# A change to a kernel

A Trainium2 kernel in raw Bass. Each change is traced through the code before it is run; then its result is given, and at the end why.

## The inputs

From the reference program:

~~~python
D_MODEL = 1024
BATCH = 1
SEQ = 512
DEPTH = 2
CHUNK = 64
N_META = 16
N_MIXERS = 2
D_FF = 4 * D_MODEL
EPS = 1e-6
M_HEADS = 8
M_DQK = D_MODEL // (2 * M_HEADS)
M_DV = D_MODEL // M_HEADS
M_QK = M_HEADS * M_DQK
M_V = M_HEADS * M_DV
M_IN = 2 * M_QK + 2 * M_V + 2 * M_HEADS
M_CHUNK = 64
A_HEADS = 8
A_DH = D_MODEL // (2 * A_HEADS)
A_DV = 2 * A_DH
Q_BLOCK = 128
SUBLN_EPS = 1e-5
N_MLSTM = (DEPTH + 1) // 2
N_DIFF = DEPTH // 2
kernel_name = "hybrid_mlstm_diffattn_stream_encoder"
_drawn_inputs = setup_inputs
def setup_inputs(seed: int = 0) -> dict:
    key = jax.random.key(seed)
    ks = jax.random.split(key, 16)
    nrm = jax.random.normal
    f32 = jnp.float32
    x = nrm(ks[0], (BATCH, SEQ, D_MODEL), f32)
    meta_tokens = nrm(ks[1], (N_META, D_MODEL), f32)
    norm_gains = 1.0 + 0.02 * nrm(ks[2], (DEPTH, 2, D_MODEL), f32)
    mlstm_w_in = nrm(ks[3], (N_MLSTM, D_MODEL, M_IN), f32) * D_MODEL ** -0.5
    ig_bias = 0.1 * nrm(ks[4], (N_MLSTM, M_HEADS), f32)
    fg_bias = jnp.linspace(3.0, 6.0, M_HEADS, dtype=f32)[None, :] + 0.1 * nrm(ks[5], (N_MLSTM, M_HEADS), f32)
    mlstm_b_gate = jnp.concatenate([ig_bias, fg_bias], axis=-1)
    mlstm_head_gain = 1.0 + 0.02 * nrm(ks[6], (N_MLSTM, M_V), f32)
    mlstm_w_out = nrm(ks[7], (N_MLSTM, M_V, D_MODEL), f32) * M_V ** -0.5
    diff_w_in = nrm(ks[8], (N_DIFF, D_MODEL, 3 * D_MODEL), f32) * D_MODEL ** -0.5
    diff_lambda = 0.1 * nrm(ks[9], (N_DIFF, 4, A_DH), f32)
    diff_head_gain = 1.0 + 0.02 * nrm(ks[10], (N_DIFF, A_HEADS * A_DV), f32)
    diff_w_out = nrm(ks[11], (N_DIFF, A_HEADS * A_DV, D_MODEL), f32) * (A_HEADS * A_DV) ** -0.5
    mlp_w_up = nrm(ks[12], (DEPTH, D_MODEL, D_FF), f32) * D_MODEL ** -0.5
    mlp_w_down = nrm(ks[13], (DEPTH, D_FF, D_MODEL), f32) * D_FF ** -0.5
    final_gain = 1.0 + 0.02 * nrm(ks[14], (D_MODEL,), f32)
    return {"x": x, "meta_tokens": meta_tokens, "norm_gains": norm_gains,
            "mlstm_w_in": mlstm_w_in, "mlstm_b_gate": mlstm_b_gate,
            "mlstm_head_gain": mlstm_head_gain, "mlstm_w_out": mlstm_w_out,
            "diff_w_in": diff_w_in, "diff_lambda": diff_lambda,
            "diff_head_gain": diff_head_gain, "diff_w_out": diff_w_out,
            "mlp_w_up": mlp_w_up, "mlp_w_down": mlp_w_down, "final_gain": final_gain}
def setup_inputs(seed=0):
    import zlib
    import numpy as np
    out = dict(_drawn_inputs(seed))
    spreads = {}
    factors = {'mlstm_head_gain': 5.08, 'diff_lambda': 8.0, 'diff_head_gain': 7.245, 'final_gain': 2.853}
    for name, (base, spread) in spreads.items():
        noise = np.random.default_rng([zlib.crc32(name.encode()), seed]).standard_normal(out[name].shape)
        drawn = base * np.exp(spread * noise) if base else spread * noise
        out[name] = __import__('jax').numpy.asarray(drawn.astype(out[name].dtype))
    for name, factor in factors.items():
        out[name] = (out[name] * factor).astype(out[name].dtype)
    return out
~~~

## The kernel

This version passes the check below. Parts that the changes do not touch are left out, as marked.

~~~python
from contextlib import ExitStack
import math
import concourse.bass as bass
from concourse import mybir
ALU = mybir.AluOpType
ACT = mybir.ActivationFunctionType
AX = mybir.AxisListType
F32 = mybir.dt.float32
F32R = mybir.dt.float32r
BF16 = mybir.dt.bfloat16
ds = bass.ds
P = 128
D = 1024
NMETA = 16
X = 512
T = NMETA + X
HALF = T // 2
CB = D // P
FF = 4096
GROUPS = FF // D
HEADS = 8
DQK = 64
GATE_COL = 3072
FG_ROW = 32
EPS = 1e-6
SUBLN_EPS = 1e-5
LAMBDA_INIT = 0.8 - 0.6 * math.exp(-0.3)
NEG = -1e30
SCORE_SCALE = DQK ** -0.5
NM_MAX = 28.0
RING = 4
RAW = 2
AHEAD = 2
MISSED = [(0, 0), (7, 6)]
U_IN0, U_OUT0, U_MLP0 = 0, 24, 32
U_IN1, U_OUT1, U_MLP1 = 96, 120, 128
U_END = 192
ALL = [(0, HALF), (HALF, HALF)]
SEQ = [(NMETA, X)]
B_NUM, B_DEN, B_TR, B_SUM = 4, 6, 4, 6
QSPLIT = 256
PIECES = [(0, 0, 256, 0, 0), (1, 128, 256, 0, 256),
          (0, 256, 528, 1, 0), (3, 384, 528, 1, 272),
          (1, 256, 528, 2, 0),
          (2, 256, 528, 3, 0), (4, 512, 528, 3, 272)]
DCOL = [sum(q[2] - q[1] for q in PIECES[:n]) for n in range(len(PIECES) + 1)]
DW = DCOL[-1]
D_FULL = DCOL[-2]
P_BANKS = [(0, 384, 0), (1, 416, 384), (2, 272, 800), (3, 272, 1072)]
DIAG = [(DCOL[0], 128), (DCOL[1], 128), (DCOL[5], 128), (DCOL[3], 128), (DCOL[6], 16)]
B_SC, B_TR1, B_PV1 = (2, 4), 6, 7
TILES0 = [(0, 128), (128, 128), (256, 128), (384, 128), (512, 16)]
TILES1 = [(16, 128), (144, 128), (272, 128), (400, 128), (0, 16)]
def wait(eng, sem, value):
    if not isinstance(value, int) or value > 0:
        eng.wait_ge(sem, value)
def heads_loop(eng, lead, step, tail=1):
    pairs = (HEADS - 1 - lead) // 2
    for h in range(-lead, 1):
        step(h, h % 2, h // 2)
    with eng.Fori(0, pairs) as i:
        step(i * 2 + 1, 1, i)
        step(i * 2 + 2, 0, i + 1)
    for h in range(2 * pairs + 1, HEADS + tail):
        step(h, h % 2, h // 2)
def exists(h):
    return not isinstance(h, int) or 0 <= h < HEADS
def program(nc, a, out):
    with ExitStack() as ctx:
        cursor = [(nc.sbuf_base + 63) // 64 * 64]
        limit = nc.sbuf_usable_end
        def place(name, shape, dt, where, end):
            size = 2 if dt == BF16 else 4
            for n in shape[1:]:
                size *= n
            size = (size + 31) // 32 * 32
            assert where[0] + size <= end, (name, where[0] + size - end)
            t = nc.alloc_sbuf_tensor_at(name, shape, dt, offset=where[0])
            where[0] += size
            return t
        def new(name, shape, dt=F32):
            return place(name, shape, dt, cursor, limit)
        h = new("h", [P, CB, T])
        y_at = cursor[0]
        yh = new("yh", [P, CB, T], F32R)
        yl = new("yl", [P, CB, T], F32R)
# ... lines 87 to 96 left out
        rb = new("rb", [P, T])
# ... lines 98 to 136 left out
        qf1 = place("qf1", [P, T], F32, w0, limit)
        kf1 = place("kf1", [P, T], F32, w0, limit)
        vf1 = place("vf1", [P, T], F32, w0, limit)
        qst = [[place(f"qst{par}{c}", [P, X], F32R, w0, limit) for c in range(2)] for par in range(2)]
        khs = [[place(f"khs{par}{c}", [P, T], F32R, w0, limit) for c in range(2)] for par in range(2)]
        kls = [[place(f"kls{par}{c}", [P, T], F32R, w0, limit) for c in range(2)] for par in range(2)]
# ... lines 143 to 154 left out
        ps = ctx.enter_context(nc.psum_tensor("ps", [P, 8, 512], F32))
        gate_rows = nc.dram_tensor("gate_rows", [2 * HEADS, T], F32).ap()
        def sem(name):
            return ctx.enter_context(nc.semaphore(name))
        def sems(names):
            return [sem(n) for n in names.split()]
# ... lines 161 to 167 left out
        split_hi, split_lo, unit_done, evac = sems("split_hi split_lo unit_done evac")
# ... lines 169 to 180 left out
        qhi_done, qlo_done, khi_done, klo_done, v_t1, vt_rd1, meta_t, meta_rd = sems(
            "qhi_done qlo_done khi_done klo_done v_t1 vt_rd1 meta_t meta_rd")
# ... lines 183 to 192 left out
        def columns(w, c0, n):
            return w.rearrange("(k p) m -> p k m", p=P)[:, :, ds(c0, n)]
        def halves(t):
            return t.rearrange("p (s n) -> p s n", s=2)
        def banks(u, spans):
            b = 2 * (u % 2)
            return ps[:, b:b + 2, 0:HALF] if len(spans) == 2 else ps[:, b, 0:X]
        def tokens(t, spans):
            return halves(t) if len(spans) == 2 else t[:, NMETA:T]
        block = ctx.enter_context(nc.Block())
        @block.sync
        def _(sp):
# ... lines 205 to 212 left out
            sp.dma_start(graw[:, :, :], columns(w_in0, GATE_COL, 16)).then_inc(small_in, 16)
            def load(slot, src, split=None):
                if split is not None:
                    sp.wait_ge(split_lo, split)
                sp.dma_start(raw[:, slot, :, :], src).then_inc(raw_in[slot], 16)
            def load_unit(slot, src, split):
                sp.wait_ge(split_lo, split)
                sp.dma_start(raw[:, slot // 2, :, P * (slot % 2):P * (slot % 2) + P], src).then_inc(unit_in[slot], 16)
            def quads(w, base, n):
                if base == 0:
                    for j in range(2):
                        load(j, columns(w, 256 * j, 256))
                with sp.Fori(1 if base == 0 else 0, n) as i:
                    for j in range(2):
                        load(j, columns(w, i * 512 + 256 * j, 256), i * 4 + (base + 2 * j - 2))
            def mlp(layer, base):
                up = a["mlp_w_up"][layer]
                down = a["mlp_w_down"][layer].rearrange("(g k p) m -> g p k m", k=CB, p=P)
                with sp.Fori(0, GROUPS) as g:
                    for j in range(4):
                        load(j % 2, columns(up, g * D + 256 * j, 256), g * 16 + (base + 2 * j - 2))
                    for j in range(4):
                        src = down[ds(g, 1), :, :, 256 * j:256 * j + 256].rearrange("g p k m -> p (g k) m")
                        load(j % 2, src, g * 16 + (base + 8 + 2 * j - 2))
# ... lines 237 to 253 left out
        def _(pool):
# ... lines 255 to 303 left out
            heads_loop(pool, 2, step0)
            pool.wait_ge(unit_done, U_IN1)
            pool.dma_start(lamv[:, :, :], a["diff_lambda"][0:1].broadcast_to([P, 4, DQK])).then_inc(lamv_in, 16)
            pool.wait_ge(z_ready, 2 * HEADS)
            pool.dma_start(gfin[:, :], a["final_gain"].rearrange("(o d) -> o d", o=1).broadcast_to([P, D])).then_inc(gfin_in, 16)
        @block.scalar
        def _(act):
            def copy(o, i, scale=1.0):
                return nc.scalar.activation(o, i, ACT.Copy, scale=scale)
            def split(u, k, layer):
                if isinstance(u, int) and u >= U_END:
                    return
                if k % 2 == 0:
                    missed = 16 * MISSED[layer][k // 2]
                    act.wait_ge(raw_in[k // 2], (u - k) * 4 + (16 - missed))
                wait(act, unit_done, u - RING + 1)
                copy(wh[:, k, :, :], raw[:, k // 2, :, P * (k % 2):P * (k % 2) + P]).then_inc(split_hi, 1)
            def split_unit(u, j, came):
                act.wait_ge(unit_in[j], came * 16)
                act.wait_ge(unit_done, u - 2)
                copy(wh[:, j, :, :], raw[:, j // 2, :, P * (j % 2):P * (j % 2) + P]).then_inc(split_hi, 1)
            def norm_prep(n, b, spans):
                t0 = spans[0][0]
                copy(yh[:, b, t0:T], h[:, b, t0:T], gains[:, 8 * n + b:8 * n + b + 1]).then_inc(yh_done, 1)
                wait(act, acc_done, 8 * n + b)
                nc.scalar.activation(abuf[:, t0:T], h[:, b, t0:T], ACT.Square).then_inc(sq_done, 1)
            def norm_factor(n, spans):
                act.wait_ge(sum_done, n + 1)
                src = ps[:, B_SUM:B_SUM + 2, 0:HALF] if len(spans) == 2 else ps[:, B_SUM, 0:X]
                nc.scalar.activation(tokens(rb[:, :], spans), src, ACT.Ln, bias=eps_d[:, 0:1], scale=1.0 / D).then_inc(ln_done, 1)
                act.wait_ge(ln_done, n + 1)
                nc.scalar.activation(tokens(rb[:, :], spans), tokens(rb[:, :], spans), ACT.Exp, scale=-0.5).then_inc(rb_ready, 1)
            def values_out(n, vt):
                act.wait_ge(v_t, n + 1)
                hd = n % HEADS
                copy(vt[:, 0:4, hd, :], ps[:, B_TR, :].rearrange("p (s e) -> p s e", e=P))
                copy(vt[0:16, 4, hd, :], ps[0:16, B_TR + 1, 0:P]).then_inc(vt_rd, 1)
            nc.scalar.preload_act_table_set("natural_log_exp_and_others")
            for u in range(AHEAD):
                split(u, u, 0)
            for c in range(CB):
                act.wait_ge(x_t, c + 1)
                copy(h[:, c, 0:NMETA], ps[:, 4 + c % 2, 0:NMETA]).then_inc(hm_rd, 1)
                if c == 0:
                    act.wait_ge(gain_rd, 1)
# ... lines 349 to 362 left out
            copy(ucol[:, 0:4, :], ps[:, B_SUM, 0:32].rearrange("p (s g) -> p s g", s=4))
            copy(ucol[0:16, 4, :], ps[0:16, B_SUM, 32:40]).then_inc(ucol_rd, 1)
            for k in range(8):
                split(U_IN0 + 8 + k + AHEAD, (k + AHEAD) % 4, 0)
# ... lines 367 to 372 left out
            for k in range(8):
                if k >= 2:
                    split(16 + k + AHEAD, (k + AHEAD) % 4, 0)
                act.wait_ge(evac, 16 + k + 1)
                nc.scalar.activation(osig[:, k, :], osig[:, k, :], ACT.Sigmoid).then_inc(sig_done, 1)
            for k in range(8):
                act.wait_ge(sig_done, k + 1)
                copy(osig[:, k, :], osig[:, k, :], gains[:, 32 + k:33 + k]).then_inc(og_done, 1)
            nc.scalar.preload_act_table_set("natural_log_exp_and_others")
            act.wait_ge(unit_done, U_OUT0)
            def step0(hd, par, pair):
                b0, b1 = 64 * par, 64 - 64 * par
                n2 = hd + 2
                if exists(n2):
# ... lines 387 to 390 left out
                    copy(qhs[par][b0:b0 + 64, :], q)
                    copy(qhs[par][b1:b1 + 64, :], q).then_inc(stack_hi, 1)
                if exists(hd + 1):
                    act.wait_ge(nrow_in[1 - par], pair * 16 + (32 if par else 16))
                    nc.scalar.activation(nmbc[1 - par][:, :], nmbc[1 - par][:, :], ACT.Exp, scale=2.0).then_inc(emn_done, 1)
                if exists(hd - 1):
# ... lines 397 to 405 left out
                if exists(hd - 1):
                    act.wait_ge(z_mul, hd)
                    copy(ah[:, ds(hd - 1, 1), :].rearrange("p o t -> p (o t)"), tbuf[:, :]).then_inc(zh_rd, 1)
                if exists(hd):
                    act.wait_ge(pv_done, hd + 1)
                    wait(act, zz_rd, hd)
                    wait(act, ssq_done, hd)
                    if isinstance(hd, int) and hd == 0:
                        act.wait_ge(evac, U_OUT0)
                    for b, t0, t1 in ((B_NUM, 0, QSPLIT), (B_NUM + 1, QSPLIT, T)):
                        copy(rb[:, t0:t1], ps[:, b, 0:t1 - t0])
# ... lines 417 to 422 left out
            def out_product(layer, base, n, spans):
                for k in range(8):
                    split(base + k + AHEAD, (k + AHEAD) % 4, layer)
                    act.wait_ge(h_ready, base_h(n) + k + 1)
                    norm_prep(n, k, spans)
            def base_h(n):
                return 8 * (n - 1)
            def up_units(layer, base, g_all, spans, factor=None):
                t0 = spans[0][0]
                for k in range(8):
                    split(base + (k + AHEAD), (k + AHEAD) % 4, layer)
                    if factor is not None and k == 0:
                        norm_factor(factor, spans)
                    act.wait_ge(relu_done, g_all * 8 + (k + 1))
                    nc.scalar.activation(abuf[:, t0:T], tbuf[:, t0:T], ACT.Square).then_inc(sqa_done, 1)
                    nc.scalar.activation(ah[:, k, t0:T], tbuf[:, t0:T], ACT.Square).then_inc(ah_done, 1)
            def mlp(layer, base, spans):
                g0 = 4 * layer
                up_units(layer, base, g0, spans, factor=2 * layer + 1)
                for k in range(8):
                    split(base + 8 + k + AHEAD, (k + AHEAD) % 4, layer)
                with act.Fori(1, GROUPS - 1) as g:
                    up_units(layer, g * 16 + base, g + g0, spans)
                    for k in range(8):
                        split(g * 16 + (base + 8 + k + AHEAD), (k + AHEAD) % 4, layer)
                last = base + 16 * (GROUPS - 1)
                up_units(layer, last, g0 + GROUPS - 1, spans)
                for k in range(8):
                    if layer == 0 and k >= 8 - AHEAD:
                        split_unit(U_IN1 + k + AHEAD - 8, k + AHEAD - 8, 1)
                    else:
                        split(last + 8 + k + AHEAD, (k + AHEAD) % 4, layer)
                    if layer == 0:
                        act.wait_ge(h_ready, base_h(2) + k + 1)
                        norm_prep(2, k, ALL)
# ... lines 458 to 461 left out
            nc.scalar.activation(lam[:, 2:4], lam[:, 0:2], ACT.Exp).then_inc(lam_act, 1)
            def scores(n, i, c):
                act.wait_ge(max_done[c], n + 1)
                if c == 0:
                    wait(act, attn_rd, n - 1)
                w = NMETA + P * (i + 1)
                b = B_SC[c]
                src = ps[:, b, 0:w] if i < 3 else ps[:, b:b + 2, 0:HALF]
                e = es[c][i % 2]
                dst = e[:, 0:w] if i < 3 else halves(e[:, :])
                nc.scalar.activation(dst, src, ACT.Exp, bias=stat[:, i % 2, c:c + 1],
                                     accum_out=stat[:, i % 2, 2 + c:3 + c]).then_inc(exp_done[c], 1)
            def turned(hd, n, i):
                act.wait_ge(at_t, n + 1)
                if i == 0:
                    wait(act, pv_done1, hd)
                copy(att[:, 0:i + 1, P * i:P * (i + 1)],
                     ps[:, B_TR1, 0:P * (i + 1)].rearrange("p (s t) -> p s t", t=P)).then_inc(at_rd, 1)
            def step1(hd, par, pair):
                n1 = hd + 1
                if exists(hd):
                    scores(hd * 4, 0, 0)
                    scores(hd * 4, 0, 1)
                if exists(n1):
                    split_unit(n1 * 3 + (U_IN1 + 2), 2, hd + 2)
                if exists(hd - 1):
                    turned(hd - 1, hd * 4 - 1, 3)
                if exists(hd):
                    act.wait_ge(v_t1, hd + 1)
                    copy(vth1[par][:, 0:4, :], ps[:, B_TR1, :].rearrange("p (s e) -> p s e", e=P))
                    copy(vth1[par][0:16, 4, :], ps[0:16, B_TR1 + 1, 0:P]).then_inc(vt_rd1, 1)
                if exists(hd - 1):
                    act.wait_ge(meta_t, hd)
                    copy(att_meta[:, :], ps[0:NMETA, B_TR1, :]).then_inc(meta_rd, 1)
                if exists(hd):
                    for c in range(2):
                        scores(hd * 4 + 1, 1, c)
                if exists(hd - 1):
                    act.wait_ge(pv_done1, hd)
                    wait(act, z_ready, hd + (HEADS - 1))
                    copy(zf[:, :], ps[:, B_PV1, :], gains[:, ds(hd + 39, 1)])
                    nc.scalar.activation(abuf[:, NMETA:T], ps[:, B_PV1, :], ACT.Square).then_inc(pv_rd1, 1)
                if exists(hd):
                    turned(hd, hd * 4, 0)
                if exists(n1):
                    act.wait_ge(evac, n1 * 3 + (U_IN1 + 1))
                    wait(act, sc_done[1], hd * 4)
                    for c in range(2):
                        b0 = 64 * c
                        last = copy(qst[1 - par][c][b0:b0 + 64, :], qf1[b0:b0 + 64, NMETA:T], SCORE_SCALE)
                    last.then_inc(qhi_done, 1)
                    split_unit(n1 * 3 + (U_IN1 + 3), 0, hd + 3)
                if exists(hd):
                    for c in range(2):
                        scores(hd * 4 + 2, 2, c)
                    turned(hd, hd * 4 + 1, 1)
                if exists(n1):
                    act.wait_ge(evac, n1 * 3 + (U_IN1 + 2))
                    for c in range(2):
                        k = kf1[64 * c:64 * c + 64, :]
                        copy(khs[1 - par][c][0:64, :], k)
                        last = copy(khs[1 - par][c][64:128, :], k)
                    last.then_inc(khi_done, 1)
                    split_unit(n1 * 3 + (U_IN1 + 4), 1, hd + 3)
                if exists(hd - 1):
                    act.wait_ge(ssq_done1, hd)
                    nc.scalar.activation(acc[:, NMETA:T], ps[:, B_PV1, :], ACT.Ln, bias=eps_s[:, 0:1]).then_inc(hln_done1, 1)
                    act.wait_ge(hln_done1, hd)
                    nc.scalar.activation(acc[:, NMETA:T], acc[:, NMETA:T], ACT.Exp, scale=-0.5).then_inc(rs_rd1, 1)
                if exists(hd):
                    for c in range(2):
                        scores(hd * 4 + 3, 3, c)
                    turned(hd, hd * 4 + 2, 2)
                if exists(hd - 1):
                    act.wait_ge(z_mul1, hd)
                    copy(ah[:, ds(hd - 1, 1), NMETA:T].rearrange("p o t -> p (o t)"), zf[:, :]).then_inc(zh_rd1, 1)
            heads_loop(act, 1, step1)
            act.wait_ge(unit_done, U_OUT1)
            out_product(1, U_OUT1, 3, SEQ)
            mlp(1, U_MLP1, SEQ)
            for i in range(4):
                act.wait_ge(out_t, i + 1)
                nc.scalar.activation(sqf[:, :].rearrange("p (b n) -> p b n", b=2), ps[:, 2 * i:2 * i + 2, :], ACT.Square,
                                     accum_out=lam[:, i:i + 1]).then_inc(fsq, 1)
                act.wait_ge(fsq, i + 1)
# ... lines 547 to 550 left out
        def _(dve):
            V = nc.vector
            def split(u, k):
                if isinstance(u, int) and u >= U_END:
                    return
                dve.wait_ge(split_hi, u + 1)
                V.tensor_tensor(wl[:, k, :, :], raw[:, k // 2, :, P * (k % 2):P * (k % 2) + P],
                                wh[:, k, :, :].bitcast(F32), ALU.subtract).then_inc(split_lo, 1)
            def norm_prep(n, b, spans):
                t0 = spans[0][0]
                dve.wait_ge(yh_done, 8 * n + b + 1)
                V.scalar_tensor_tensor(yl[:, b, t0:T], h[:, b, t0:T], gains[:, 8 * n + b:8 * n + b + 1],
                                       yh[:, b, t0:T].bitcast(F32), ALU.mult, ALU.subtract).then_inc(y_ready, 1)
                dve.wait_ge(sq_done, 8 * n + b + 1)
                if b == 0:
                    V.tensor_copy(acc[:, t0:T], abuf[:, t0:T]).then_inc(acc_done, 1)
                else:
                    dve.wait_ge(acc_done, 8 * n + b)
                    V.tensor_tensor(acc[:, t0:T], acc[:, t0:T], abuf[:, t0:T], ALU.add).then_inc(acc_done, 1)
            def scaled(u, k, spans, dest):
                dve.wait_ge(unit_done, u + 1)
                V.tensor_tensor(tokens(dest, spans), banks(k, spans), tokens(rb[:, :], spans), ALU.mult).then_inc(evac, 1)
            dve.wait_ge(gain_t, 1)
            V.tensor_copy(gains[:, :], ps[:, 7, 0:48]).then_inc(gain_rd, 1)
            dve.wait_ge(small_in, 6 * 16)
            dve.wait_ge(gw_zero, 2)
            V.tensor_copy(gwh[:, :, 0:HEADS], graw[:, :, 0:HEADS])
            V.tensor_copy(gwh[:, :, FG_ROW:FG_ROW + HEADS], graw[:, :, HEADS:2 * HEADS]).then_inc(gwh_done, 1)
            dve.wait_ge(gwh_done, 1)
            V.tensor_tensor(gwl[:, :, 0:HEADS], graw[:, :, 0:HEADS], gwh[:, :, 0:HEADS].bitcast(F32), ALU.subtract)
            V.tensor_tensor(gwl[:, :, FG_ROW:FG_ROW + HEADS], graw[:, :, HEADS:2 * HEADS],
                            gwh[:, :, FG_ROW:FG_ROW + HEADS].bitcast(F32), ALU.subtract).then_inc(gw_ready, 1)
            for u in range(AHEAD):
                split(u, u)
# ... lines 585 to 591 left out
            dve.wait_ge(gate_mm, 1)
            V.tensor_tensor(halves(gi[:, :]), ps[ig, 4:6, 0:HALF], halves(rb[ig, :]), ALU.mult).then_inc(gate_dve, 1)
            V.tensor_tensor(halves(gx[fg, :]), ps[fg, 4:6, 0:HALF], halves(rb[fg, :]), ALU.mult).then_inc(gate_dve, 1)
            dve.wait_ge(gate_dve, 1)
            V.tensor_scalar(gi[:, :], gi[:, :], bias_i[:, 0:1], None, ALU.add).then_inc(gate_dve, 1)
            dve.wait_ge(gate_dve, 2)
            V.tensor_scalar(gx[fg, :], gx[fg, :], bias_f[fg, 0:1], None, ALU.add).then_inc(gate_dve, 1)
            dve.wait_ge(gate_act, 3)
            V.scalar_tensor_tensor(glf[ig, :], gx[fg, :], 0.0, gln[fg, :], ALU.min, ALU.subtract).then_inc(gate_dve, 1)
            dve.wait_ge(gate_dve, 5)
            V.tensor_tensor_scan(gb[:, :], gone[ig, :], glf[ig, :], 0.0, ALU.mult, ALU.add).then_inc(gate_dve, 1)
            dve.wait_ge(gate_dve, 6)
            V.tensor_tensor(gu[:, :], gi[:, :], gb[:, :], ALU.subtract).then_inc(gate_dve, 1)
            dve.wait_ge(gate_dve, 7)
            V.tensor_tensor_scan(gm[:, :], gu[:, :], gu[:, :], 0.0, ALU.max, ALU.max).then_inc(gate_dve, 1)
            dve.wait_ge(gate_dve, 8)
            V.tensor_tensor(gnm[:, :], gb[:, :], gm[:, :], ALU.add).then_inc(gate_dve, 1)
            dve.wait_ge(gate_dve, 9)
            V.tensor_scalar(gnm[:, :], gnm[:, :], -1.0, NM_MAX, ALU.mult, ALU.min).then_inc(gate_dve, 1)
            def blk(t, j):
                return t[:, ds(j, 1), :].rearrange("p o t -> p (o t)")
# ... lines 613 to 624 left out
            def step0(hd, par, pair):
                b0, b1 = 64 * par, 64 - 64 * par
                n1, n2 = hd + 1, hd + 2
                if exists(n1):
# ... lines 629 to 634 left out
                    V.scalar_tensor_tensor(dm[0:16, D_FULL:DW], ps[0:16, 3, 272:288], SCORE_SCALE, dm[0:16, D_FULL:DW],
                                           ALU.mult, ALU.mult).then_inc(p_ready, 1)
                if exists(hd - 1):
                    dve.wait_ge(ssq_done, hd)
# ... lines 639 to 641 left out
                    V.scalar_tensor_tensor(acc[:, QSPLIT:T], acc[:, QSPLIT:T], EPS, ps[:, B_DEN + 1, 0:T - QSPLIT],
                                           ALU.mult, ALU.add).then_inc(t_rd, 1)
                if exists(n2):
                    dve.wait_ge(stack_hi, hd + 3)
# ... lines 646 to 648 left out
                    V.tensor_tensor(qls[par][b1:b1 + 64, :], q, qhs[par][b0:b0 + 64, :].bitcast(F32),
                                    ALU.subtract).then_inc(stack_lo, 1)
                    if isinstance(n2, int) and n2 < 2:
                        dve.wait_ge(ucol_rd, 1)
# ... lines 653 to 659 left out
                if exists(hd - 1):
                    dve.wait_ge(zz_rd, hd)
                    dve.wait_ge(rs_rd, hd)
                    V.tensor_tensor(tbuf[:, :], tbuf[:, :], acc[:, :], ALU.mult).then_inc(z_mul, 1)
                    dve.wait_ge(zh_rd, hd)
                    V.tensor_tensor(blk(al, hd - 1), tbuf[:, :], blk(ah, hd - 1).bitcast(F32), ALU.subtract).then_inc(z_ready, 1)
                if exists(hd):
                    dve.wait_ge(den_sq, hd + 1)
                    dve.wait_ge(emn_done, hd + 1)
                    V.tensor_tensor(acc[:, :], acc[:, :], nmbc[par][:, :], ALU.max).then_inc(x_rd, 1)
            heads_loop(dve, 2, step0)
            def residual(u, k, b, spans, ready=None):
                dve.wait_ge(unit_done, u + 1)
                ins = V.tensor_tensor(tokens(h[:, b, :], spans), banks(k, spans), tokens(h[:, b, :], spans), ALU.add)
                ins.then_inc(evac, 1)
                if ready is not None:
                    dve.wait_ge(evac, u + 1)
                    V.nop().then_inc(h_ready, 1)
            def out_product(base, n, spans):
                for k in range(8):
                    split(base + k + AHEAD, (k + AHEAD) % 4)
                    residual(base + k, k, k, spans, ready=n)
                    norm_prep(n, k, spans)
            def up_units(base, spans, g_all, factor=None):
                t0 = spans[0][0]
                for k in range(8):
# ... lines 686 to 689 left out
                    V.scalar_tensor_tensor(tokens(tbuf[:, :], spans), banks(k, spans), 0.0, tokens(rb[:, :], spans),
                                           ALU.max, ALU.mult).then_inc(evac, 1)
                    dve.wait_ge(evac, base + (k + 1))
                    V.nop().then_inc(relu_done, 1)
                    dve.wait_ge(ah_done, g_all * 8 + (k + 1))
                    V.tensor_tensor(al[:, k, t0:T], abuf[:, t0:T], ah[:, k, t0:T].bitcast(F32), ALU.subtract).then_inc(a_ready, 1)
            def down_units(base, spans):
                for k in range(8):
                    split(base + (k + AHEAD), (k + AHEAD) % 4)
                    residual(base + k, k, k, spans)
            def mlp(layer, base, spans):
                g0 = 4 * layer
                up_units(base, spans, g0, factor=2 * layer + 1)
                down_units(base + 8, spans)
                with dve.Fori(1, GROUPS - 1) as g:
                    up_units(g * 16 + base, spans, g + g0)
                    down_units(g * 16 + (base + 8), spans)
                last = base + 16 * (GROUPS - 1)
                up_units(last, spans, g0 + GROUPS - 1)
                for k in range(8):
                    split(last + 8 + k + AHEAD, (k + AHEAD) % 4)
                    residual(last + 8 + k, k, k, spans, ready=layer)
                    if layer == 0:
                        norm_prep(2, k, ALL)
# ... lines 714 to 717 left out
            V.tensor_tensor(lamv[:, 0, :], lamv[:, 0, :], lamv[:, 1, :], ALU.mult)
            V.tensor_tensor(lamv[:, 2, :], lamv[:, 2, :], lamv[:, 3, :], ALU.mult).then_inc(lam_dve, 1)
            dve.wait_ge(lam_dve, 1)
            V.tensor_reduce(lam[:, 0:2], lamv[:, :, :].rearrange("p (a b) d -> p a b d", b=2)[:, :, 0, :], AX.X, ALU.add).then_inc(lam_dve, 1)
            dve.wait_ge(lam_act, 1)
            V.scalar_tensor_tensor(lam[:, 4:5], lam[:, 3:4], -LAMBDA_INIT, lam[:, 2:3], ALU.add, ALU.subtract).then_inc(lam_dve, 1)
            V.tensor_scalar(gains[:, 40:48], gains[:, 40:48], 1.0 - LAMBDA_INIT, None, ALU.mult).then_inc(lam_dve, 1)
            dve.wait_ge(lam_dve, 4)
            def maxima(n, i):
                for c in range(2):
                    dve.wait_ge(sc_done[c], n + 1)
                    w = NMETA + P * (i + 1)
                    if i < 3:
                        V.tensor_reduce(stat[:, i % 2, c:c + 1], ps[:, B_SC[c], 0:w], AX.X, ALU.max,
                                        negate=True).then_inc(max_done[c], 1)
                    else:
                        V.tensor_reduce(stat[:, i % 2, c:c + 1], ps[:, B_SC[c]:B_SC[c] + 2, 0:HALF], AX.XY, ALU.max,
                                        negate=True).then_inc(max_done[c], 1)
            def weights(hd, n, i):
                w = NMETA + P * (i + 1)
                dve.wait_ge(exp_done[0], n + 1)
                dve.wait_ge(exp_done[1], n + 1)
                V.reciprocal(stat[:, i % 2, 4:6], stat[:, i % 2, 2:4]).then_inc(rden_rd, 1)
                dve.wait_ge(rden_rd, n + 1)
                V.tensor_scalar(stat[:, i % 2, 6:7], stat[:, i % 2, 5:6], lam[:, 4:5], None, ALU.mult).then_inc(nlam_rd, 1)
                dve.wait_ge(nlam_rd, n + 1)
                e = es[0][i % 2], es[1][i % 2]
                V.tensor_scalar(e[1][:, 0:w], e[1][:, 0:w], stat[:, i % 2, 6:7], None, ALU.mult).then_inc(e1_rd, 1)
                dve.wait_ge(e1_rd, n + 1)
                wait(dve, at_t, n - 3)
                if i == 0:
                    wait(dve, meta_t, hd)
                V.scalar_tensor_tensor(attn[:, i, 0:w], e[0][:, 0:w], stat[:, i % 2, 4:5], e[1][:, 0:w],
                                       ALU.mult, ALU.add).then_inc(attn_rd, 1)
            def step1(hd, par, pair):
                n1 = hd + 1
                if exists(hd):
                    wait(dve, v_t1, hd)
                    scaled(hd * 3 + (U_IN1 + 2), 0, ALL, vf1[:, :])
                    maxima(hd * 4, 0)
                    weights(hd, hd * 4, 0)
                if exists(n1):
                    split(n1 * 3 + (U_IN1 + 2), 2)
                if exists(hd):
                    maxima(hd * 4 + 1, 1)
                    weights(hd, hd * 4 + 1, 1)
                if exists(n1):
                    scaled(n1 * 3 + U_IN1, 0, SEQ, qf1[:, :])
                    split(n1 * 3 + (U_IN1 + 3), 0)
                    dve.wait_ge(qhi_done, n1 + 1)
                    for c in range(2):
                        b0, b1 = 64 * c, 64 - 64 * c
                        last = V.scalar_tensor_tensor(qst[1 - par][c][b1:b1 + 64, :], qf1[b0:b0 + 64, NMETA:T], SCORE_SCALE,
                                                      qst[1 - par][c][b0:b0 + 64, :].bitcast(F32), ALU.mult, ALU.subtract)
                    last.then_inc(qlo_done, 1)
                if exists(hd):
                    maxima(hd * 4 + 2, 2)
                    weights(hd, hd * 4 + 2, 2)
                if exists(n1):
                    scaled(n1 * 3 + (U_IN1 + 1), 0, ALL, kf1[:, :])
                    split(n1 * 3 + (U_IN1 + 4), 1)
                    dve.wait_ge(khi_done, n1 + 1)
                    for c in range(2):
                        b0 = 64 * c
                        for b in (0, 64):
                            last = V.tensor_tensor(kls[1 - par][c][b:b + 64, :], kf1[b0:b0 + 64, :],
                                                   khs[1 - par][c][b0:b0 + 64, :].bitcast(F32), ALU.subtract)
                    last.then_inc(klo_done, 1)
                if exists(hd):
                    maxima(hd * 4 + 3, 3)
                if exists(hd - 1):
                    dve.wait_ge(rs_rd1, hd)
                    V.tensor_tensor(zf[:, :], zf[:, :], acc[:, NMETA:T], ALU.mult).then_inc(z_mul1, 1)
                if exists(hd):
                    weights(hd, hd * 4 + 3, 3)
                if exists(hd - 1):
                    dve.wait_ge(zh_rd1, hd)
                    V.tensor_tensor(blk(al, hd - 1)[:, NMETA:T], zf[:, :], blk(ah, hd - 1)[:, NMETA:T].bitcast(F32),
                                    ALU.subtract).then_inc(z_ready, 1)
            heads_loop(dve, 1, step1)
            out_product(U_OUT1, 3, SEQ)
            mlp(1, U_MLP1, SEQ)
            dve.wait_ge(gfin_in, 16)
            for i in range(4):
                dve.wait_ge(frs, i + 1)
                V.scalar_tensor_tensor(fin[:, i, :].rearrange("p (b n) -> p b n", b=2), ps[:, 2 * i:2 * i + 2, :],
                                       lam[:, i:i + 1], gfin[:, :].rearrange("p (b n) -> p b n", b=2),
                                       ALU.mult, ALU.mult).then_inc(fmul, 1)
        @block.tensor
        def _(pe):
            mm = nc.tensor.matmul
            def blocks(u, slot, mh, ml, spans, bank, free, kb0=0, kb1=CB, block_wait=None):
                if kb0 == 0:
                    pe.wait_ge(split_lo, u + 1)
                    wait(pe, evac, free)
                for kb in range(kb0, kb1):
                    if block_wait is not None:
                        block_wait(kb)
                    for n, (w, m) in enumerate(((wh, mh), (wh, ml), (wl, mh))):
                        for s, (t0, w_) in enumerate(spans):
                            last = mm(ps[:, bank + s, 0:w_], w[:, slot, kb, :], m[:, kb, t0:t0 + w_],
                                      start=(kb == 0 and n == 0), stop=(kb == CB - 1 and n == 2))
                if kb1 == CB:
                    last.then_inc(unit_done, 1)
            def unit(u, k, mh, ml, spans, block_wait=None):
                blocks(u, k % 4, mh, ml, spans, 2 * (k % 2), u - 1, block_wait=block_wait)
            def mean_squares(n, spans):
                pe.wait_ge(acc_done, 8 * n + 8)
                for s, (t0, w) in enumerate(spans):
                    last = mm(ps[:, B_SUM + s, 0:w], ones[:, :], acc[:, t0:t0 + w], start=True, stop=True)
                last.then_inc(sum_done, 1)
            def turn_values(n, u, vf, tiles):
                pe.wait_ge(evac, u + 1)
                wait(pe, vt_rd, n)
                for s, (t0, w) in enumerate(tiles):
                    o = ps[:, B_TR, P * s:P * (s + 1)] if w == P else ps[0:w, B_TR + 1, 0:P]
                    last = nc.tensor.transpose(o, vf[:, n % 2, t0:t0 + w], ident[:, :])
                last.then_inc(v_t, 1)
            def y_block(n):
                return lambda kb: pe.wait_ge(y_ready, 8 * n + kb + 1)
# ... lines 838 to 848 left out
            pe.wait_ge(gw_ready, 1)
            pe.wait_ge(hm_rd, CB)
            for kb in range(CB):
                pe.wait_ge(y_ready, kb + 1)
# ... lines 853 to 858 left out
            mean_squares(0, ALL)
            pe.wait_ge(hx_rd, CB)
            for k in range(4):
                unit(k, k, yh, yl, ALL)
# ... lines 863 to 880 left out
            def step0(hd, par, pair):
                if exists(hd + 1):
                    pe.wait_ge(stack_lo, hd + 2)
                    wait(pe, p_ready, hd + 1)
                    if isinstance(hd, int) and hd < 0:
                        pe.wait_ge(evac, U_OUT0)
                    o = 1 - par
                    for n, (j, t0, t1, b, c) in enumerate(PIECES):
# ... lines 889 to 916 left out
            def z_block(layer):
                return lambda kb: pe.wait_ge(z_ready, HEADS * layer + kb + 1)
            def mlp(layer, base, spans):
                g0 = 4 * layer
                def group(u0, g, first=False):
                    for k in range(8):
                        unit(u0 + k, k, yh, yl, spans, y_block(2 * layer + 1) if first and k == 0 else None)
                        if first and k == 0:
                            mean_squares(2 * layer + 1, spans)
                    for k in range(8):
                        unit(u0 + (8 + k), k, ah, al, spans,
                             (lambda kb: pe.wait_ge(a_ready, g * 8 + (kb + 1))) if k == 0 else None)
                group(base, g0, True)
                with pe.Fori(1, GROUPS) as g:
                    group(g * 16 + base, g + g0)
            def out_product(base, layer, spans):
                for k in range(8):
                    unit(base + k, k, ah, al, spans, z_block(layer) if k == 0 else None)
            out_product(U_OUT0, 0, ALL)
            mlp(0, U_MLP0, ALL)
            def part(n1, j, kb0, kb1, block_wait=None):
                blocks(n1 * 3 + (U_IN1 + j), j, yh, yl, SEQ if j == 0 else ALL, 0, n1 * 3 + (U_IN1 + j),
                       kb0, kb1, block_wait)
            def scores(n, i, par):
                w = NMETA + P * (i + 1)
                cuts = [(0, w)] if i < 3 else ALL
                for c in range(2):
                    wait(pe, exp_done[c], n)
                    q = qst[par][c][:, P * i:P * (i + 1)]
                    for s, (t0, w_) in enumerate(cuts):
                        o = ps[:, B_SC[c] + s, 0:w_]
                        masked = s == len(cuts) - 1
                        mm(o, q, khs[par][c][:, t0:t0 + w_], start=True, stop=False)
                        last = mm(o, q, kls[par][c][:, t0:t0 + w_], start=False, stop=not masked)
                        if masked:
                            last = mm(o[:, w_ - 64:w_], neg_row[:, :], one_row[:, :], start=False, stop=True)
                    last.then_inc(sc_done[c], 1)
            def turn(n, i):
                pe.wait_ge(attn_rd, n + 1)
                wait(pe, at_rd, n)
                for s in range(i + 1):
                    last = nc.tensor.transpose(ps[:, B_TR1, P * s:P * (s + 1)],
                                               attn[:, i, NMETA + P * s:NMETA + P * (s + 1)], ident[:, :])
                last.then_inc(at_t, 1)
            def output(n, par):
                pe.wait_ge(meta_rd, n + 1)
                mm(ps[:, B_PV1, :], vth1[par][0:NMETA, 4, :], att_meta[:, :], start=True, stop=False)
                for s in range(4):
                    last = mm(ps[:, B_PV1, P * s:X], vth1[par][:, s, :], att[:, s, P * s:X], start=False, stop=(s == 3))
                last.then_inc(pv_done1, 1)
            def turn_meta(n):
                pe.wait_ge(vt_rd1, min(n + 2, HEADS) if isinstance(n, int) else n + 2)
                pe.wait_ge(at_rd, n * 4 + 4)
                for i in range(4):
                    last = nc.tensor.transpose(ps[0:NMETA, B_TR1, P * i:P * (i + 1)], attn[:, i, 0:NMETA], ident[:, :])
                last.then_inc(meta_t, 1)
            def squares(n):
                pe.wait_ge(pv_rd1, n + 1)
                mm(ps[:, B_PV1, :], head_mean[:, :], abuf[:, NMETA:T], start=True, stop=True).then_inc(ssq_done1, 1)
            def step1(hd, par, pair):
                n1, nxt = hd + 1, exists(hd + 1)
                if exists(hd):
                    pe.wait_ge(qlo_done, n1)
                    pe.wait_ge(klo_done, n1)
                    scores(hd * 4, 0, par)
                if exists(hd - 1):
                    turn(hd * 4 - 1, 3)
                if nxt:
                    if isinstance(hd, int) and hd < 0:
                        part(n1, 0, 0, CB, y_block(2))
                        mean_squares(2, ALL)
                    else:
                        part(n1, 0, 0, 3)
                if exists(hd):
                    pe.wait_ge(evac, hd * 3 + (U_IN1 + 3))
                    wait(pe, at_rd, hd * 4)
                    wait(pe, hln_done1, hd - 1)
                    for s, (t0, w) in enumerate(TILES1):
                        o = ps[:, B_TR1, P * s:P * (s + 1)] if w == P else ps[0:w, B_PV1, 0:P]
                        last = nc.tensor.transpose(o, vf1[:, t0:t0 + w], ident[:, :])
                    last.then_inc(v_t1, 1)
                    if nxt:
                        part(n1, 0, 3, 6)
                if exists(hd - 1):
                    turn_meta(hd - 1)
                if exists(hd):
                    scores(hd * 4 + 1, 1, par)
                if exists(hd - 1):
                    output(hd - 1, 1 - par)
                if exists(hd):
                    if nxt:
                        part(n1, 0, 6, CB)
                    wait(pe, meta_rd, hd)
                    wait(pe, vt_rd1, hd + 1)
                    turn(hd * 4, 0)
                if nxt:
                    part(n1, 1, 0, 4)
                if exists(hd):
                    scores(hd * 4 + 2, 2, par)
                    turn(hd * 4 + 1, 1)
                if nxt:
                    part(n1, 1, 4, CB)
                if exists(hd - 1):
                    squares(hd - 1)
                if nxt:
                    part(n1, 2, 0, 2)
                if exists(hd):
                    scores(hd * 4 + 3, 3, par)
                    turn(hd * 4 + 2, 2)
                if nxt:
                    part(n1, 2, 2, CB)
            heads_loop(pe, 1, step1)
            out_product(U_OUT1, 1, SEQ)
            mlp(1, U_MLP1, SEQ)
            pe.wait_ge(evac, U_END)
            for i in range(4):
                for c in range(CB):
                    last = nc.tensor.transpose(ps[:, 2 * i + c // 4, P * (c % 4):P * (c % 4 + 1)],
                                               h[:, c, NMETA + P * i:NMETA + P * (i + 1)], ident[:, :])
                last.then_inc(out_t, 1)
_INS = ["x", "meta_tokens", "norm_gains", "mlstm_w_in", "mlstm_b_gate", "mlstm_head_gain", "mlstm_w_out",
        "diff_w_in", "diff_lambda", "diff_head_gain", "diff_w_out", "mlp_w_up", "mlp_w_down", "final_gain"]
_OUTS = [((1, X, D), "float32")]
def kernel(**inputs):
# ... lines 1041 to 1046 left out
    for name in _INS:
        arr = _np.ascontiguousarray(inputs[name])
        arrays[f"in_{name}_dram"] = arr
        args[name] = nc.dram_tensor(f"in_{name}_dram", arr.shape, _mybir.dt.from_np(arr.dtype), kind="ExternalInput").ap()
    shape, dtype = _OUTS[0]
    out = nc.dram_tensor("out_0_dram", shape, _mybir.dt.from_np(_np.dtype(dtype)), kind="ExternalOutput").ap()
# ... lines 1053 to 1056 left out
~~~

## The check

Each version is built for the chip and then run in the instruction-level simulator with its race detector on. The run must end, and the outputs must be finite and agree with the reference within bounds. A version can fail by a data race, a semaphore race, a deadlock, NaN or inf, wrong values, a read of memory that it has not written, or a refusal by the build. The simulator fills memory that was never written with NaN and refuses most reads of bytes that still belong to an earlier tile.

## Change 1, to the kernel above

~~~diff
--- before.py
+++ after.py
@@ -49,6 +49,7 @@
 P_BANKS = [(0, 384, 0), (1, 416, 384), (2, 272, 800), (3, 272, 1072)]
 DIAG = [(DCOL[0], 128), (DCOL[1], 128), (DCOL[5], 128), (DCOL[3], 128), (DCOL[6], 16)]
 B_SC, B_TR1, B_PV1 = (2, 4), 6, 7
+B_Q1 = 3
 TILES0 = [(0, 128), (128, 128), (256, 128), (384, 128), (512, 16)]
 TILES1 = [(16, 128), (144, 128), (272, 128), (400, 128), (0, 16)]
 def wait(eng, sem, value):
@@ -477,6 +478,10 @@
                     wait(act, pv_done1, hd)
                 copy(att[:, 0:i + 1, P * i:P * (i + 1)],
                      ps[:, B_TR1, 0:P * (i + 1)].rearrange("p (s t) -> p s t", t=P)).then_inc(at_rd, 1)
+            def keys_hi(par, c):
+                k = kf1[64 * c:64 * c + 64, :]
+                copy(khs[1 - par][c][0:64, :], k)
+                copy(khs[1 - par][c][64:128, :], k).then_inc(khi_done, 1)
             def step1(hd, par, pair):
                 n1 = hd + 1
                 if exists(hd):
@@ -517,21 +522,21 @@
                     turned(hd, hd * 4 + 1, 1)
                 if exists(n1):
                     act.wait_ge(evac, n1 * 3 + (U_IN1 + 2))
+                    keys_hi(par, 0)
+                if exists(hd):
                     for c in range(2):
-                        k = kf1[64 * c:64 * c + 64, :]
-                        copy(khs[1 - par][c][0:64, :], k)
-                        last = copy(khs[1 - par][c][64:128, :], k)
-                    last.then_inc(khi_done, 1)
+                        scores(hd * 4 + 3, 3, c)
+                if exists(n1):
+                    keys_hi(par, 1)
+                if exists(hd):
+                    turned(hd, hd * 4 + 2, 2)
+                if exists(n1):
                     split_unit(n1 * 3 + (U_IN1 + 4), 1, hd + 3)
                 if exists(hd - 1):
                     act.wait_ge(ssq_done1, hd)
                     nc.scalar.activation(acc[:, NMETA:T], ps[:, B_PV1, :], ACT.Ln, bias=eps_s[:, 0:1]).then_inc(hln_done1, 1)
                     act.wait_ge(hln_done1, hd)
                     nc.scalar.activation(acc[:, NMETA:T], acc[:, NMETA:T], ACT.Exp, scale=-0.5).then_inc(rs_rd1, 1)
-                if exists(hd):
-                    for c in range(2):
-                        scores(hd * 4 + 3, 3, c)
-                    turned(hd, hd * 4 + 2, 2)
                 if exists(hd - 1):
                     act.wait_ge(z_mul1, hd)
                     copy(ah[:, ds(hd - 1, 1), NMETA:T].rearrange("p o t -> p (o t)"), zf[:, :]).then_inc(zh_rd1, 1)
@@ -567,9 +572,9 @@
                 else:
                     dve.wait_ge(acc_done, 8 * n + b)
                     V.tensor_tensor(acc[:, t0:T], acc[:, t0:T], abuf[:, t0:T], ALU.add).then_inc(acc_done, 1)
-            def scaled(u, k, spans, dest):
+            def scaled(u, k, spans, dest, src=None):
                 dve.wait_ge(unit_done, u + 1)
-                V.tensor_tensor(tokens(dest, spans), banks(k, spans), tokens(rb[:, :], spans), ALU.mult).then_inc(evac, 1)
+                V.tensor_tensor(tokens(dest, spans), src or banks(k, spans), tokens(rb[:, :], spans), ALU.mult).then_inc(evac, 1)
             dve.wait_ge(gain_t, 1)
             V.tensor_copy(gains[:, :], ps[:, 7, 0:48]).then_inc(gain_rd, 1)
             dve.wait_ge(small_in, 6 * 16)
@@ -749,6 +754,12 @@
                     wait(dve, meta_t, hd)
                 V.scalar_tensor_tensor(attn[:, i, 0:w], e[0][:, 0:w], stat[:, i % 2, 4:5], e[1][:, 0:w],
                                        ALU.mult, ALU.add).then_inc(attn_rd, 1)
+            def keys_lo(n1, par, c):
+                dve.wait_ge(khi_done, n1 * 2 + (c + 1))
+                for b in (0, 64):
+                    last = V.tensor_tensor(kls[1 - par][c][b:b + 64, :], kf1[64 * c:64 * c + 64, :],
+                                           khs[1 - par][c][0:64, :].bitcast(F32), ALU.subtract)
+                last.then_inc(klo_done, 1)
             def step1(hd, par, pair):
                 n1 = hd + 1
                 if exists(hd):
@@ -762,7 +773,7 @@
                     maxima(hd * 4 + 1, 1)
                     weights(hd, hd * 4 + 1, 1)
                 if exists(n1):
-                    scaled(n1 * 3 + U_IN1, 0, SEQ, qf1[:, :])
+                    scaled(n1 * 3 + U_IN1, 0, SEQ, qf1[:, :], ps[:, B_Q1, :])
                     split(n1 * 3 + (U_IN1 + 3), 0)
                     dve.wait_ge(qhi_done, n1 + 1)
                     for c in range(2):
@@ -775,21 +786,19 @@
                     weights(hd, hd * 4 + 2, 2)
                 if exists(n1):
                     scaled(n1 * 3 + (U_IN1 + 1), 0, ALL, kf1[:, :])
-                    split(n1 * 3 + (U_IN1 + 4), 1)
-                    dve.wait_ge(khi_done, n1 + 1)
-                    for c in range(2):
-                        b0 = 64 * c
-                        for b in (0, 64):
-                            last = V.tensor_tensor(kls[1 - par][c][b:b + 64, :], kf1[b0:b0 + 64, :],
-                                                   khs[1 - par][c][b0:b0 + 64, :].bitcast(F32), ALU.subtract)
-                    last.then_inc(klo_done, 1)
                 if exists(hd):
                     maxima(hd * 4 + 3, 3)
+                if exists(n1):
+                    keys_lo(n1, par, 0)
+                if exists(hd):
+                    weights(hd, hd * 4 + 3, 3)
+                if exists(n1):
+                    keys_lo(n1, par, 1)
                 if exists(hd - 1):
                     dve.wait_ge(rs_rd1, hd)
                     V.tensor_tensor(zf[:, :], zf[:, :], acc[:, NMETA:T], ALU.mult).then_inc(z_mul1, 1)
-                if exists(hd):
-                    weights(hd, hd * 4 + 3, 3)
+                if exists(n1):
+                    split(n1 * 3 + (U_IN1 + 4), 1)
                 if exists(hd - 1):
                     dve.wait_ge(zh_rd1, hd)
                     V.tensor_tensor(blk(al, hd - 1)[:, NMETA:T], zf[:, :], blk(ah, hd - 1)[:, NMETA:T].bitcast(F32),
@@ -935,8 +944,11 @@
             out_product(U_OUT0, 0, ALL)
             mlp(0, U_MLP0, ALL)
             def part(n1, j, kb0, kb1, block_wait=None):
-                blocks(n1 * 3 + (U_IN1 + j), j, yh, yl, SEQ if j == 0 else ALL, 0, n1 * 3 + (U_IN1 + j),
-                       kb0, kb1, block_wait)
+                free = n1 * 3 + (U_IN1 + (-2, 0, 2)[j])
+                if isinstance(n1, int):
+                    free = max(free, U_IN1)
+                blocks(n1 * 3 + (U_IN1 + j), j, yh, yl, SEQ if j == 0 else ALL, B_Q1 if j == 0 else 0,
+                       free, kb0, kb1, block_wait)
             def scores(n, i, par):
                 w = NMETA + P * (i + 1)
                 cuts = [(0, w)] if i < 3 else ALL
@@ -977,7 +989,7 @@
                 n1, nxt = hd + 1, exists(hd + 1)
                 if exists(hd):
                     pe.wait_ge(qlo_done, n1)
-                    pe.wait_ge(klo_done, n1)
+                    pe.wait_ge(klo_done, n1 * 2)
                     scores(hd * 4, 0, par)
                 if exists(hd - 1):
                     turn(hd * 4 - 1, 3)
@@ -986,7 +998,7 @@
                         part(n1, 0, 0, CB, y_block(2))
                         mean_squares(2, ALL)
                     else:
-                        part(n1, 0, 0, 3)
+                        part(n1, 0, 0, 2)
                 if exists(hd):
                     pe.wait_ge(evac, hd * 3 + (U_IN1 + 3))
                     wait(pe, at_rd, hd * 4)
@@ -996,10 +1008,12 @@
                         last = nc.tensor.transpose(o, vf1[:, t0:t0 + w], ident[:, :])
                     last.then_inc(v_t1, 1)
                     if nxt:
-                        part(n1, 0, 3, 6)
+                        part(n1, 0, 2, 5)
                 if exists(hd - 1):
                     turn_meta(hd - 1)
                 if exists(hd):
+                    if nxt:
+                        part(n1, 0, 5, 6)
                     scores(hd * 4 + 1, 1, par)
                 if exists(hd - 1):
                     output(hd - 1, 1 - par)
@@ -1018,13 +1032,13 @@
                     part(n1, 1, 4, CB)
                 if exists(hd - 1):
                     squares(hd - 1)
-                if nxt:
-                    part(n1, 2, 0, 2)
-                if exists(hd):
+                if exists(hd):
+                    if nxt:
+                        pe.wait_ge(evac, n1 * 3 + (U_IN1 + 1))
                     scores(hd * 4 + 3, 3, par)
                     turn(hd * 4 + 2, 2)
                 if nxt:
-                    part(n1, 2, 2, CB)
+                    part(n1, 2, 0, CB)
             heads_loop(pe, 1, step1)
             out_product(U_OUT1, 1, SEQ)
             mlp(1, U_MLP1, SEQ)
~~~

### Trace

1. The hunks in order.
 - `B_Q1 = 3`: a name for PSUM bank 3.
 - ScalarE: `keys_hi(par, c)` splits the key copies by `c`, with one `khi_done` increment each, two per head. `scores(hd * 4 + 3, 3, c)` and `turned(hd, hd * 4 + 2, 2)` move up around them, and `split_unit(n1 * 3 + (U_IN1 + 4), 1, ...)` and the Ln/Exp pair now follow.
 - VectorE: `scaled` gains `src`. `keys_lo(n1, par, c)` replaces the low-part loop, with two `klo_done` increments per head. Query evacuation reads `ps[:, B_Q1, :]`, and the slot 1 `split` moves behind `z_mul1`.
 - TensorE: `part` puts j=0 into bank 3 with new `free` values. The `klo_done` wait becomes `n1 * 2`, the query pieces become 0-2, 2-5, 5-6 and 6-8, an evac wait precedes `scores(hd * 4 + 3, ...)`, and values run whole after it.

2. Does bank 3 still hold scores when `part(n1, 0, 0, 2)` starts? `B_SC` is (2, 4), and `cuts` reaches `b + 1` only for i=3, so bank 3 is used by n = 4*hd-1 of the previous head. At hd=1, `scores(4, 0, par)` precedes the part and does `wait(pe, exp_done[0], 4)`, which is the Exp of n=3. That Exp itself waits `max_done`, so the VectorE reduction has also read the bank. Matmuls run in program order, so the query part starts after both reads.
 For i=1 and i=2 the widths are 272 and 400 columns, inside banks 2 and 4. Interleaving with an open query group in bank 3 is harmless, since `start` clears only its own bank.

3. Can i=3 scores overwrite unread queries? At hd=0, `pe.wait_ge(evac, n1 * 3 + (U_IN1 + 1))` asks for 100. Query unit 99 evacuates as increment 100. At hd=7 there is no next head, so neither query nor wait exists. This holds.

4. The `free` counts. For n1=0, `max(free, U_IN1)` gives 96, 96, 98: the MLP is evacuated before q and k, and v waits for evacuation of k (unit 97, count 98). For n1=1: q asks 97 (q of head 0), k asks 99 (v of head 0, unit 98), v asks 101 (k, unit 100). For n1=7: 115, 117, 119. k and v share banks 0 and 1, and each waits for the other's last read. In the Fori, hd runs 1 to 6, so n1 is at least 2 and no clamp is needed.

5. Slots of `wh` and `wl`. The ScalarE order stays v(n1), q(n1+1), k(n1+1). For n1=1 the last is u=103, waiting `unit_done` 101, so k of head 1 (unit 100) has finished with slot 1. VectorE keeps the same order and waits `split_hi`. At n1=7 the units are 120 and 121, the two that `out_product` expects ahead. Counts agree.

6. Semaphores `khi_done` and `klo_done`. For n1=0: `keys_lo` waits 1, then 2, and `keys_hi` increments to 1, then 2. For n1=4: 9 and 10. For n1=7: 15 and 16. TensorE at head hd waits `n1 * 2`, which is 2 at hd=0 and 16 at hd=7, the full count. Each increment sits on the later of two copies in one strict FIFO queue.

7. Could the new order form a cycle? Take hd=0.
 - TensorE finishes k(1), then waits evac 100. VectorE evacuates q(1) after `weights` of i=1, which needs nothing from the i=3 scores.
 - VectorE evacuates k(1), then `maxima` i=3 needs only the scores. ScalarE does `keys_hi` c=0 after evac 101, then Exp i=3 after `max_done`, then c=1.
 - VectorE `keys_lo` c=0, `weights` i=3 and `keys_lo` c=1 meet those in the same order. `turned` i=2 needs TensorE's turn after scores i=3. `split` of slot 1 needs `split_hi` from ScalarE's `split_unit`, which waits for its weight load and for k(1) done.
 - For hd-1, `z_mul1` needs `rs_rd1`, and ScalarE reaches it after that split. TensorE's `squares` comes before scores i=3.
 No cycle appears.

8. Are the reused key buffers safe? `khs[1 - par]` was last read by scores of head hd-1, all issued on TensorE before k(n1). ScalarE waits evac of k(n1), which follows that unit's completion. `kf1` is rewritten next step by VectorE, behind `keys_lo` through TensorE's `klo_done` wait and the next key unit's `unit_done`, and behind ScalarE's copies through the `khi_done` wait.

9. Operands of the changed `keys_lo` instruction, c by c. The line reads `kf1[64 * c:64 * c + 64, :]` and `khs[1 - par][c][0:64, :].bitcast(F32)`. The removed loop read `khs[1 - par][c][b0:b0 + 64, :]` with `b0 = 64 * c`.
 For c=0 both inputs start at partition 0. For c=1 `kf1` starts at partition 64 and `khs` at partition 0. Both are SBUF tensors, as `place` shows. Values are the same, since `keys_hi` copies the same `k` into both halves of `khs`, so no number betrays it.
 Is it legal? The Trainium skill, in "VectorE: DVE Perf Modes", states that the compiler back end compares the start partitions of the SBUF inputs of `tensor_tensor`, among others, and refuses the instruction when they differ (NCC_IBIR297). It also describes such an instruction as the first half of a chip hang with a later VectorE instruction. `V.tensor_tensor(..., ALU.subtract)` with starts 64 and 0 is exactly that form, and it is emitted from the first step, at hd=-1 with c=1. Nothing at run time avoids it.

10. Do printed neighbours share that form? The query low part reads `qf1[b0:...]` with `qst[...][b0:...]`, same start. The gate lines pair `gx[fg]` with `gln[fg]` and `ps[fg]` with `rb[fg]`. Only the output starts elsewhere, as in `kls[..][b:b + 64]`, and the rule names inputs only. The changed line stands alone.

11. Remaining places. `src or banks(k, spans)` takes the bank 3 slice of 512 columns against `rb[:, NMETA:T]`, 512 columns, one PSUM operand. `ssq_done1` and `hln_done1` keep their partners: while the next step has a head, the next writer of bank 7, the values transpose, waits `hln_done1`. Lines of step0 and up_units are partly left out, but the changed names do not depend on them.

12. Weighing. Banks, counts and ordering hold on the trips traced. The one fault is the c=1 `tensor_tensor` with inputs at partitions 64 and 0, certain on every schedule and met at build, before any run. The forecast is a refusal by the build. The remaining doubt is whether this build applies that operand check; if it did not, the values would come out right in a simulator.

Verdict before the run: the build refuses it (chance of passing: 10 in 100).

### Result

The version passed the check.

## Why change 1 passed

A near version failed with a data race:

~~~text
PsumBankConflict: PSUM bank conflict (core 0): DVE READ(ps) and the earlier PE WRITE(ps) both use PSUM bank 0, partitions 0-31, and nothing orders them: the earlier instruction is PE instruction #5057 and engine DVE is only synchronized with PE instructions through #5012.
Prior Instruction I-7879 :  PE Matmult out=[dt.float32@ps_set:[[4096, 128], [1, 264]]] in=[dt.float32r@yl_51_set+3696:[[4224, 128], [1, 264]], dt.float32r@wh_54_set+1920:[[4096, 128], [1, 128]]] start_tensor_calc=False stop_tensor_calc=False tile_size=(128, 128) tile_position=(0, 0) 
[cut]
~~~

From that version to this one:

~~~diff
--- before.py
+++ after.py
@@ -573,7 +573,7 @@
                     dve.wait_ge(acc_done, 8 * n + b)
                     V.tensor_tensor(acc[:, t0:T], acc[:, t0:T], abuf[:, t0:T], ALU.add).then_inc(acc_done, 1)
-            def scaled(u, k, spans, dest):
+            def scaled(u, k, spans, dest, src=None):
                 dve.wait_ge(unit_done, u + 1)
-                V.tensor_tensor(tokens(dest, spans), banks(k, spans), tokens(rb[:, :], spans), ALU.mult).then_inc(evac, 1)
+                V.tensor_tensor(tokens(dest, spans), src or banks(k, spans), tokens(rb[:, :], spans), ALU.mult).then_inc(evac, 1)
             dve.wait_ge(gain_t, 1)
             V.tensor_copy(gains[:, :], ps[:, 7, 0:48]).then_inc(gain_rd, 1)
@@ -774,5 +774,5 @@
                     weights(hd, hd * 4 + 1, 1)
                 if exists(n1):
-                    scaled(n1 * 3 + U_IN1, 0, SEQ, qf1[:, :])
+                    scaled(n1 * 3 + U_IN1, 0, SEQ, qf1[:, :], ps[:, B_Q1, :])
                     split(n1 * 3 + (U_IN1 + 3), 0)
                     dve.wait_ge(qhi_done, n1 + 1)
@@ -945,6 +945,9 @@
             mlp(0, U_MLP0, ALL)
             def part(n1, j, kb0, kb1, block_wait=None):
+                free = n1 * 3 + (U_IN1 + (-2, 0, 2)[j])
+                if isinstance(n1, int):
+                    free = max(free, U_IN1)
                 blocks(n1 * 3 + (U_IN1 + j), j, yh, yl, SEQ if j == 0 else ALL, B_Q1 if j == 0 else 0,
-                       n1 * 3 + (U_IN1 + (0 if j == 1 else j)), kb0, kb1, block_wait)
+                       free, kb0, kb1, block_wait)
             def scores(n, i, par):
                 w = NMETA + P * (i + 1)
~~~

The query unit now has its own bank: `B_Q1 if j == 0 else 0` writes bank 3. So `free` for keys, `n1 * 3 + U_IN1`, asks only for the previous head's value evacuation (99 at n1=1), not the query's (100). That is safe only if the query evacuation leaves bank 0 alone, which `scaled(n1 * 3 + U_IN1, 0, SEQ, qf1[:, :], ps[:, B_Q1, :])` with `src or banks(k, spans)` ensures.

The near version kept the old call, so `banks(0, SEQ)` read bank 0. The PE matmul in the message has `wh` offset 1920 (slot 1, block 7), `yl` offset 3696 (block 7) and 264 columns: a key unit's last block. The DVE partner is cut, but of the printed VectorE reads of bank 0 only the query evacuation fits: the keys' `free` covers the previous value evacuation, a key evacuation waits for the key unit itself, and the query evacuation's printed wait, `unit_done`, covers only the query unit. The rule, from the message and the PSUM page: two engines on one bank and quadrant must be ordered. The `free` change does not cure this; it lowers only j=0's count, 99 to 97 at n1=1.

Bank 3 is kept from the i=3 scores by `pe.wait_ge(evac, n1 * 3 + (U_IN1 + 1))` before them and `exp_done` after. The `keys_lo` operands at partitions 64 and 0 did not stop the build.

The trace in hindsight. Step 9 went wrong. "refuses the instruction when they differ (NCC_IBIR297)" is the Trainium skill's account of the compiler back end; that this check's build applies it was assumed. The result shows only that this check did not refuse the pair. Nothing printed showed the refusal would be met. Step 12 and the verdict went wrong with it: "certain on every schedule and met at build" states as certain what the same step then names as its remaining doubt.

Step 9 also called it "the first half of a chip hang" without following the skill's held rule. After the c=1 instruction R is quadrant 2; its twin has `khs` at quadrant 0, and the next one (`zf`, or `split`'s `raw` at hd=-1 and hd=0) starts at 0, so each is held. By that model trn2 has no hang (not run on a chip). The passing version has this operand pair.

Step 11 named the bank 3 slice in `src or banks(k, spans)` but checked only its width and the count of PSUM operands, and step 4 never said that keys no longer wait for the query evacuation, the very dependence the near run exposed. The counts in steps 2 to 6 recount correctly.

To carry over. When a matmul result moves to another PSUM bank and a later unit's wait does not cover its evacuation, check that the evacuating read names the new bank. For VectorE inputs in different quadrants, follow the held rule through the next instructions, and do not take a compiler refusal for the check's.
